# A change to a kernel

A Trainium2 kernel in Tile for eight cores. Each change is traced through the code before it is run; then its result is given, and at the end why.

## The inputs

From the reference program:

~~~python
D_MODEL = 1024
BATCH = 1
SEQ = 256
DEPTH = 2
BLOCK = 128
MLA_HEADS = 8
MLA_NOPE = 64
MLA_ROPE = 32
MLA_V = 64
MLA_Q_RANK = 256
MLA_KV_RANK = 128
ROPE_BASE = 10000.0
CONV_CH = 256
CONV_GROUPS = 4
CONV_WIDTH = 31
SWA_HEADS = 4
SWA_KV_HEADS = 2
SWA_HEAD_DIM = 64
WINDOW = 128
MLA_OUT = MLA_HEADS * MLA_V
SWA_OUT = SWA_HEADS * SWA_HEAD_DIM
D_MIX = MLA_OUT + CONV_CH + SWA_OUT
IN_SPLITS = (MLA_Q_RANK, MLA_KV_RANK, MLA_ROPE, 2 * CONV_CH,
             SWA_HEADS * SWA_HEAD_DIM, SWA_KV_HEADS * SWA_HEAD_DIM, SWA_KV_HEADS * SWA_HEAD_DIM)
D_IN = 256 + 128 + 32 + 512 + 256 + 128 + 128
N_SUBKEYS = 128
N_EXPERTS = N_SUBKEYS * N_SUBKEYS
PEER_HEADS = 8
PEER_QDIM = 256
PEER_TOPK = 16
DN_ALPHA = (2 * DEPTH) ** 0.25
DN_BETA = (8 * DEPTH) ** -0.25
EPS = 1e-6
ADA_SCALE = 0.1
kernel_name = "hybrid_mla_conformer_swa_peer_deepnorm"
_drawn_inputs = setup_float32
def setup_float32(seed: int = 0) -> dict:
    key = jax.random.key(0)
    ks = jax.random.split(key, 32)
    f32 = jnp.float32
    L, D = DEPTH, D_MODEL
    def nrm(k, shape, scale):
        return jax.random.normal(k, shape, f32) * scale
    def gain(k, shape):
        return 1.0 + 0.02 * jax.random.normal(k, shape, f32)
    return {
        "x": nrm(ks[0], (BATCH, SEQ, D), 1.0),
        "c": nrm(ks[1], (BATCH, D), 1.0),
        "w_ada": nrm(ks[2], (L, D, 6 * D), ADA_SCALE * D ** -0.5),
        "b_ada": nrm(ks[3], (L, 6 * D), 0.02),
        "w_in": nrm(ks[4], (L, D, D_IN), D ** -0.5),
        "g_q": gain(ks[5], (L, MLA_Q_RANK)),
        "w_uq": nrm(ks[6], (L, MLA_Q_RANK, MLA_HEADS * (MLA_NOPE + MLA_ROPE)), MLA_Q_RANK ** -0.5),
        "g_kv": gain(ks[7], (L, MLA_KV_RANK)),
        "w_ukv": nrm(ks[8], (L, MLA_KV_RANK, MLA_HEADS * (MLA_NOPE + MLA_V)), MLA_KV_RANK ** -0.5),
        "w_dw": nrm(ks[9], (L, CONV_WIDTH, CONV_CH), CONV_WIDTH ** -0.5),
        "b_dw": nrm(ks[10], (L, CONV_CH), 0.02),
        "g_conv": gain(ks[11], (L, CONV_CH)),
        "b_conv": nrm(ks[12], (L, CONV_CH), 0.02),
        "w_pw": nrm(ks[13], (L, CONV_CH, CONV_CH), CONV_CH ** -0.5),
        "b_pw": nrm(ks[14], (L, CONV_CH), 0.02),
        "sinks": nrm(ks[15], (L, SWA_HEADS), 1.0),
        "w_o": nrm(ks[16], (L, D_MIX, D), DN_BETA * D_MIX ** -0.5),
        "g_ln1": gain(ks[17], (L, D)),
        "b_ln1": nrm(ks[18], (L, D), 0.02),
        "w_pq": nrm(ks[19], (L, D, PEER_HEADS * PEER_QDIM), D ** -0.5),
        "sub_keys": nrm(ks[20], (L, PEER_HEADS, 2, N_SUBKEYS, PEER_QDIM // 2), (PEER_QDIM // 2) ** -0.5),
        "u_tab": nrm(ks[21], (L, N_EXPERTS, D), D ** -0.5),
        "v_tab": nrm(ks[22], (L, N_EXPERTS, D), DN_BETA),
        "g_ln2": gain(ks[23], (L, D)),
        "b_ln2": nrm(ks[24], (L, D), 0.02),
    }
def setup_float32(seed=0):
    import zlib
    import numpy as np
    out = dict(_drawn_inputs(seed))
    spreads = {}
    factors = {'g_q': 4.278, 'g_kv': 3.329, 'g_conv': 2.699, 'b_conv': 3.123, 'sinks': 5.752}
    for name, (base, spread) in spreads.items():
        noise = np.random.default_rng([zlib.crc32(name.encode()), seed]).standard_normal(out[name].shape)
        drawn = base * np.exp(spread * noise) if base else spread * noise
        out[name] = __import__('jax').numpy.asarray(drawn.astype(out[name].dtype))
    for name, factor in factors.items():
        out[name] = (out[name] * factor).astype(out[name].dtype)
    return out
def setup_inputs():
    return {k: jnp.asarray(v).astype(jnp.bfloat16) for k, v in setup_float32(0).items()}
~~~

## The kernel

This version passes the check below. Parts that the changes do not touch are left out, as marked.

~~~python
import math
import ml_dtypes
import numpy as np
import concourse.bass as bass
from concourse import mybir
BF = mybir.dt.bfloat16
F32 = mybir.dt.float32
I32 = mybir.dt.int32
ALU = mybir.AluOpType
ACTF = mybir.ActivationFunctionType
AX = mybir.AxisListType
ALL8 = ("core_a", "core_b", "hbm")
# ... lines 13 to 27 left out
NROWS = 2 * sum(n for _, n in ROWS)
GATE_GROUPS = (0, 3)
def bc(ap, shape):
    return ap.to_broadcast(shape)
class K:
# ... lines 33 to 36 left out
    def consts(self):
# ... lines 38 to 75 left out
        nc.sync.dma_start(out=self.core_t[:], in_=crt[bass.ds(self.pid_sp, 1), :, :].rearrange("o p f -> p (o f)"))
# ... lines 77 to 83 left out
        self.load_wmask = lambda: nc.sync.dma_start(out=self.wmask[:], in_=wmt[bass.ds(self.pid_sp % 2, 1), :, :].rearrange("o p f -> p (o f)"))
# ... lines 85 to 94 left out
    def gate(self, ap):
        i = self.nscr % 32
        self.nscr += 1
        o = self.scr[0:1, 2 * i:2 * i + 1]
        if ap.dtype == BF:
            o = self.scr[0:1, 2 * i:2 * i + 1].bitcast(BF)
        self.nc.sync.dma_start(out=o, in_=ap)
    def load_c(self):
        nc = self.nc
        self.cst = self.sp.tile([128, 4], BF, name="cst")
        nc.sync.dma_start(out=self.cst[:], in_=self.ins["c"][0, :].rearrange("(p q) -> p q", q=4))
    def load_early(self):
        nc, ins = self.nc, self.ins
        st = self.wp.tile([112, 256], BF, name="vstage0", tag="vstage0")
        nc.sync.dma_start(out=st[0:48, :], in_=ins["b_ada"][:, :].rearrange("l (r f) -> (l r) f", f=256))
        nc.sync.dma_start(out=st[48:110, :], in_=ins["w_dw"][:, :, :].rearrange("l w f -> (l w) f"))
        nc.sync.dma_start(out=st[110:112, :], in_=ins["g_q"][:, :])
        self.gkv = self.sp.tile([128, 2], BF, name="gkv")
        nc.sync.dma_start(out=self.gkv[:], in_=ins["g_kv"][:, :].rearrange("l p -> p l"))
        self.vst0 = st
    def load_vectors(self):
        nc, ins, sp = self.nc, self.ins, self.sp
        st = self.wp.tile([NROWS, 256], BF, name="vstage", tag="vstage")
        sk = sp.tile([128, 2, 1], BF, name="sink")
        nc.sync.dma_start(out=sk[:], in_=ins["sinks"][:, bass.ds(self.pid_sp // 2, 1)].partition_broadcast(128))
        self.vst = (st, sk)
        r0 = 0
        for nm, n in ROWS:
            nc.sync.dma_start(out=st[r0:r0 + 2 * n, :], in_=ins[nm][:, :].rearrange("l (r f) -> (l r) f", f=256))
            r0 += 2 * n
    def unpack_early(self):
        nc, sp = self.nc, self.sp
        ps = self.pp.tile([128, 112], F32, name="vps0", tag="a")
        nc.tensor.transpose(ps[:], self.vst0[:].bitcast(F32), self.identf[0:112, 0:112])
        raw = self.wp.tile([128, 112], F32, name="vraw0", tag="vraw0")
        nc.vector.tensor_copy(raw[:], ps[:])
# ... lines 131 to 136 left out
    def unpack_taps(self):
# ... lines 138 to 140 left out
        nc.vector.tensor_copy(wd[:], bc(rb[:, :, 0:1], [128, 62, 2]))
# ... lines 142 to 151 left out
    def unpack_vectors(self):
        nc, sp = self.nc, self.sp
        st, sk = self.vst
        ps = self.pp.tile([128, NROWS], F32, name="vps", tag="a")
        nc.tensor.transpose(ps[:], st[:].bitcast(F32), self.identf[0:NROWS, 0:NROWS])
        raw = self.wp.tile([128, NROWS], F32, name="vraw", tag="vraw")
        nc.vector.tensor_copy(raw[:], ps[:])
# ... lines 159 to 161 left out
        for nm, n in ROWS:
            for l in range(2):
                self.vec[l][nm] = v[:, r0 + l * n:r0 + l * n + n, :].rearrange("p r two -> p (r two)")
# ... lines 165 to 167 left out
        for i, nm in enumerate(("g_ln1", "b_ln1", "g_ln2", "b_ln2")):
            for l in range(2):
                self.vec[l]["a" + nm] = va[:, 8 * i + 4 * l:8 * i + 4 * l + 4, :].rearrange("p r two -> p (r two)")
# ... lines 171 to 176 left out
    def ada_load(self, l, gp):
# ... lines 178 to 180 left out
        for g in range(2):
            nc.sync.dma_start(out=t[:, :, g, :], in_=src[:, :, 2 * gp + g, bass.ds((self.pid_sp // 2) * 256, 256)])
        return t
    def ada_mm(self, t, mine):
        nc = self.nc
        ps = self.pp.tile([128, 4, 2], F32, name="adaps", tag="a")
        for g in range(2):
            for par in range(2):
                for q in range(4):
                    w = t[:, q, g, :].rearrange("p (m two) -> p m two", two=2)[:, :, par]
                    nc.tensor.matmul(ps[:, 2 * g + par, :], lhsT=w, rhs=self.cs[:, q, :], start=(q == 0), stop=(q == 3))
        nc.vector.tensor_reduce(mine, ps[:], AX.X, ALU.add)
    def exchange(self, *jobs):
        tc = self.tc
        with tc.collective(replica_groups=GROUPS, shared_outs=[j[0] for j in jobs], sems=len(jobs)) as cc:
            incs = []
            for k, (dst, src, rp, ra) in enumerate(jobs):
                kw = dict(repeat=rp) if rp else dict(rearrange=ra)
# ... lines 199 to 205 left out
    def silu_c(self):
# ... lines 207 to 209 left out
        nc.vector.tensor_copy(cs[:], self.cst[:])
        nc.vector.tensor_scalar(e[:], cs[:], -80.0, None, ALU.max)
        nc.scalar.activation(e[:], e[:], ACTF.Exp, scale=-1.0)
        nc.vector.tensor_scalar(e[:], e[:], 1.0, None, ALU.add)
# ... lines 214 to 217 left out
        nc.vector.tensor_tensor(self.cs[:, :, 1], cs[:], self.cs[:, :, 0], ALU.subtract)
    def mod_add(self, l, gp, n, every):
        nc = self.nc
        e = every.rearrange("p (cc kh) (g par) -> p cc kh g par", kh=2, par=2)
        for g in range(2 * n):
            gg = 2 * gp + g
            o = self.mod[l][:, gg, :, :]
            nc.vector.tensor_tensor(o, e[:, :, 0, g, :], e[:, :, 1, g, :], ALU.add)
            b = self.vec[l]["b_ada"][:, 8 * gg:8 * gg + 8].rearrange("p (c two) -> p c two", two=2)
            if gg in GATE_GROUPS:
                nc.vector.tensor_tensor(o, o, b, ALU.add)
            else:
                f = o.rearrange("p c two -> p (c two)")
                nc.vector.scalar_tensor_tensor(f, f, 1.0, b.rearrange("p c two -> p (c two)"), ALU.add, ALU.add)
    def modv(self, l, g):
        return self.mod[l][:, g, :, :].rearrange("p c two -> p (c two)")
    def fold(self, g, b, sc1, sh, nm):
        nc = self.nc
        G = self.sp.tile([128, 8], F32, name="G" + nm)
        B = self.sp.tile([128, 8], F32, name="B" + nm)
        nc.gpsimd.tensor_tensor(G[:], g, sc1, ALU.mult)
        nc.gpsimd.tensor_tensor(B[:], b, sc1, ALU.mult)
        nc.gpsimd.tensor_tensor(B[:], B[:], sh, ALU.add)
# ... lines 241 to 257 left out
    def derive_kr(self, copies):
# ... lines 259 to 261 left out
        for copy, (g, o, a, n) in zip(copies, ((0, 0, 384, 32), (1, 0, 400, 16), (1, 16, 384, 16))):
            copy(t4[:, :, g, :, o:o + n], bc(w["lat"][:, :, a:a + n].unsqueeze(2), [128, 8, 4, n]))
        w["kr"] = t[:]
    def load_up_proj(self, l):
        nc, ins, wp, w = self.nc, self.ins, self.wp, self.w
        st = self.up.tile([128, 16, 96], BF, name="w_uqs", tag="ust")
        nc.sync.dma_start(out=st[:], in_=ins["w_uq"][l, :, :].rearrange("(p two) (h n) -> p (two h) n", two=2, n=96))
        w["uqs"] = st
# ... lines 270 to 272 left out
    def derive_uq(self, copy, copy2):
        st = self.w["uqs"]
        t = self.wp.tile([128, 16, 128], BF, name="w_uq", tag="w_uq")
        copy(t[:, :, 0:96], st[:])
        copy2(t[:, :, 96:112], st[:, :, 80:96])
        copy2(t[:, :, 112:128], st[:, :, 64:80])
# ... lines 279 to 291 left out
    def derive_keys(self):
        nc, w = self.nc, self.w
        ps = self.pp.tile([128, 2, 128], BF, name="ksps", tag="a")
        for p in range(2):
            nc.tensor.transpose(ps[:, p, :], w["ks"][:, p, :], self.identb)
        kT = self.wp.tile([128, 2, 128], F32, name="kT", tag="kT")
        nc.scalar.copy(kT[:], ps[:])
        w["kT"] = kT[:]
    def load_w_o(self, l):
        nc, w = self.nc, self.w
        t = self.wp.tile([128, 8, 1024], BF, name="w_o", tag="w_o")
        wo = self.ins["w_o"][l, :, :]
        for m in range(2):
            nc.sync.dma_start(out=t[:, 2 * m:2 * m + 2, :], in_=wo[256 * m:256 * m + 256, :].rearrange("(m p) n -> p m n", p=128))
        nc.sync.dma_start(out=t[:, 4:6, :], in_=wo[768:1024, :].rearrange("(m p) n -> p m n", p=128))
# ... lines 307 to 309 left out
    def make_diag(self, l, par):
# ... lines 311 to 313 left out
        self.nc.vector.tensor_tensor(o, bc(idp.unsqueeze(1), [128, 31, 64, 2]),
                                     bc(self.vec[l]["wdup"].unsqueeze(2), [128, 31, 64, 2]), ALU.mult)
        self.w.setdefault("dg", [None, None])[par] = t
    def u_load(self, l, h):
        st = self.up.tile([128, 2, 1024], BF, name="ust", tag="ust")
        self.nc.sync.dma_start(out=st[:], in_=self.ins["u_tab"][l, 256 * h:256 * h + 256, :].rearrange("(i j) d -> j i d", j=128))
        self.ust[(l, h)] = st
    def u_unit(self, l, h, engines=None):
        nc = self.nc
        if h == 0:
            self.UT = self.tp.tile([128, 4, 16, 128], F32, name="UT", tag="UT")
        st = self.ust.pop((l, h))
        sf = st[:].rearrange("p i d -> p (i d)").bitcast(F32).rearrange("p (i c m) -> p i c m", i=2, c=4)
        evacs = []
        for i in range(2):
            ps = self.pp.tile([128, 4, 128], F32, name="utps", tag="u")
            for c in range(4):
                nc.tensor.transpose(ps[:, c, :], sf[:, i, c, :], self.identf)
            evacs.append(lambda copy, i=i, ps=ps: copy(self.UT[:, :, 2 * h + i, :], ps[:]))
        return evacs
    def bg_pe(self, n):
        self.late = n
    def bg(self, n=1, vector=()):
        for k in range(n):
            if self.bg_queue:
                for i, e in enumerate(self.u_unit(*self.bg_queue.pop(0))):
                    e(self.nc.vector.tensor_copy if i in vector else self.nc.scalar.copy)
    def v_load(self, l, hs):
        if 0 in hs:
            self.V = self.tp.tile([128, 16, 1024], BF, name="V", tag="V")
        for h in hs:
            self.nc.sync.dma_start(out=self.V[:, 2 * h:2 * h + 2, :], in_=self.ins["v_tab"][l, 256 * h:256 * h + 256, :].rearrange("(i j) d -> j i d", j=128))
# ... lines 346 to 352 stand in the diff
        nc.vector.tensor_tensor(x[:, sl], mix, bc(nm["gate"][:, sl].unsqueeze(2), [128, m, 32]), ALU.mult)
        nc.vector.tensor_tensor(x[:, sl], x[:, sl], nm["ax"][:, sl], ALU.add)
        nc.scalar.activation(sq[:, sl], x[:, sl], ACTF.Square)
        if unit:
            self.bg(1)
        nc.vector.tensor_reduce(st[:, k, 0, :], x[:, sl].rearrange("p c t -> p t c"), AX.X, ALU.add)
        nc.vector.tensor_reduce(st[:, k, 1, :], sq[:, sl].rearrange("p c t -> p t c"), AX.X, ALU.add)
        nm["k"] += 1
    def norm_sums(self, nm, k):
        self.nc.tensor.matmul(nm["ps"][:].rearrange("p a t -> p (a t)"), lhsT=self.ones[1024][:], rhs=nm["st"][:, k].rearrange("p a t -> p (a t)"),
                              start=(k == 0), stop=(k == nm["n"] - 1))
    def norm_end(self, nm, G, nbg=0):
        nc, kp, x, ps = self.nc, self.kp, nm["x"], nm["ps"]
        xc = kp.tile([128, 8, 32], F32, name="xc", tag="p1b")
        self.bg_pe(nbg)
        u = kp.tile([128, 8, 32], F32, name="xcg", tag="p1c")
        def between():
            nc.vector.tensor_tensor(xc[:], x[:], bc(ps[:, 0:1, :], [128, 8, 32]), ALU.subtract)
            nc.vector.tensor_tensor(u[:], xc[:], bc(G.unsqueeze(2), [128, 8, 32]), ALU.mult)
        rstd = self.stats(ps, between)
        nc.vector.tensor_tensor(u[:], u[:], bc(rstd[:].unsqueeze(1), [128, 8, 32]), ALU.mult)
        return xc, rstd, u
    def pair(self, u, B):
        nc, kp = self.nc, self.kp
        m = kp.tile([128, 2, 8, 32], BF, name="hm", tag="hm")
        Bb = bc(B.unsqueeze(2), [128, 8, 32])
        nc.vector.tensor_tensor(m[:, 0, :, :], u[:], Bb, ALU.add)
        return m, lambda: (nc.vector.tensor_tensor(u[:], u[:], Bb, ALU.add),
                           nc.vector.tensor_tensor(m[:, 1, :, :], u[:], m[:, 0, :, :], ALU.subtract))
    def scaled(self, xc, rstd, g, b):
        nc = self.nc
        x = self.kp.tile([128, 8, 32], F32, name="ax", tag="ax")
        nc.vector.tensor_tensor(x[:], xc[:], bc(rstd[:].unsqueeze(1), [128, 8, 32]), ALU.mult)
        nc.vector.tensor_tensor(x[:], x[:], bc(g.unsqueeze(2), [128, 8, 32]), ALU.mult)
        nc.vector.tensor_tensor(x[:], x[:], bc(b.unsqueeze(2), [128, 8, 32]), ALU.add)
        return x
    def stats(self, ps, between):
        nc, kp = self.nc, self.kp
        m2 = kp.tile([128, 32], F32, name="m2", tag="m2")
        nc.scalar.activation(m2[:], ps[:, 0, :], ACTF.Square)
        var = kp.tile([128, 32], F32, name="var", tag="var")
        nc.vector.tensor_tensor(var[:], ps[:, 1, :], m2[:], ALU.subtract)
        nc.vector.tensor_scalar(var[:], var[:], 0.0, EPS, ALU.max, ALU.add)
# ... lines 396 to 402 left out
    def scaled_x(self, x):
        ax = self.kp.tile([128, 8, 32], F32, name="ax", tag="ax")
        self.nc.gpsimd.tensor_scalar(ax[:], x[:], ALPHA, None, ALU.mult)
        return ax
    def load_x(self):
        nc = self.nc
        xo = self.up.tile([32, 1024], BF, name="xo", tag="ust")
        nc.sync.dma_start(out=xo[:], in_=self.ins["x"][0, bass.ds(self.pid_sp * 32, 32), :])
        self.xo = xo
    def unpack_x(self):
        nc = self.nc
        xof = self.xo[:].bitcast(F32)
        ps = self.pp.tile([128, 4, 32], F32, name="xops", tag="a")
        for c in range(4):
            nc.tensor.transpose(ps[:, c, :], xof[:, 128 * c:128 * c + 128], self.identf[0:32, 0:32])
        xr = self.kp.tile([128, 4, 32], F32, name="xr", tag="p1a")
        nc.vector.tensor_copy(xr[:], ps[:])
# ... lines 420 to 423 left out
    def mixer(self, l, hm):
        nc, pp, kp, w, v = self.nc, self.pp, self.kp, self.w, self.vec[l]
# ... lines 426 to 428 left out
        def proj(*groups):
            n = 0
            for outs in groups:
                for hl in range(2):
                    for out, cols in outs:
                        for c in range(8):
                            nc.tensor.matmul(out, lhsT=cols(c), rhs=hm[:, hl, c, :], start=(n == 0), stop=(n == 16 * sum(map(len, groups)) - 1))
# ... lines 436 to 448 left out
        def sigmoid1():
            nc.vector.tensor_scalar(e[:], e[:], 1.0, None, ALU.add)
# ... lines 451 to 455 left out
        nc.vector.tensor_tensor(cg[:], pl[:, 0:3, :], bc(v["g3"].unsqueeze(2), [128, 3, 32]), ALU.mult)
        nc.vector.tensor_tensor(sq[:, 2, :], sq[:, 0, :], sq[:, 1, :], ALU.add)
        ch = kp.tile([128, 2, 3, 32], BF, name="ch", tag="ch")
        nc.vector.tensor_copy(ch[:, 0, :, :], cg[:])
        nc.vector.tensor_tensor(ch[:, 1, :, :], cg[:], ch[:, 0, :, :], ALU.subtract)
# ... lines 461 to 467 left out
        s2 = ms[:, 768:1792].rearrange("p (s q t) -> p s q t", s=8, q=4)
        ph = pp.tile([128, 8, 32], F32, name="ph", tag="a")
        for h in range(8):
            for par in range(2):
                for hl in range(2):
                    nc.tensor.matmul(ph[:, h, :], lhsT=w["uq"][:, 8 * par + h, :], rhs=ch[:, hl, par, :], start=(par + hl == 0), stop=(par + hl == 2))
        pk = pp.tile([128, 8, 32], F32, name="pk_", tag="u")
        for h in range(8):
            for hl in range(2):
                nc.tensor.matmul(pk[:, h, :], lhsT=w["ukv"][:, 128 * h:128 * h + 128], rhs=ch[:, hl, 2, :], start=(hl == 0), stop=(hl == 1))
        kr = kp.tile([128, 2, 32], F32, name="kr", tag="kr")
        nc.vector.tensor_tensor(kr[64:128, :, :], pkr[64:128, :, :], ct[64:128, 32:96].rearrange("p (g t) -> p g t", g=2), ALU.mult)
        nc.vector.tensor_tensor(kr[64:128, 0, :], kr[64:128, 0, :], kr[64:128, 1, :], ALU.add)
        nc.scalar.copy(s1[64:128, :, 1, :], bc(kr[64:128, 0:1, :], [64, 8, 32]))
        tq = kp.tile([128, 32], F32, name="tq", tag="tq")
        nc.vector.tensor_tensor(tq[:], ct[:, 0:32], ri[:, 0, :], ALU.mult)
        nc.vector.tensor_tensor(s1[:, :, 0, :], ph[:], bc(tq[:].unsqueeze(1), [128, 8, 32]), ALU.mult)
        rkv = bc(ri[:, 1:2, :], [128, 8, 32])
        nc.vector.tensor_tensor(s1[0:64, :, 1, :], pk[0:64, :, :], rkv[0:64], ALU.mult)
        nc.vector.tensor_tensor(s1[64:128, :, 2, :], pk[64:128, :, :], rkv[64:128], ALU.mult)
        nc.gpsimd.memset(s1[0:64, :, 2, :], 0.0)
        r1 = kp.tile([128, 3, 8, 32], F32, name="r1", tag="r1")
        self.a2a(s1, r1[:], "R p S q t -> S p q R t")
        if l == 0:
            self.gate(s1[64:65, 0, 2, 0:1])
            self.loads(l, 0)
        conv_gate()
        sigmoid0()
        sigmoid1()
        psq = pp.tile([128, 2, 32], F32, name="psq", tag="a")
        proj([(psq[:, m, :], lambda c, m=m: rest[:, c, 512 + 128 * m:640 + 128 * m]) for m in range(2)])
        pcv = pp.tile([128, 2, 32], F32, name="pcv", tag="a")
        proj([(pcv[:, m, :], lambda c, m=m: two(rest[:, c, 0:256], m)) for m in range(2)])
        psk = pp.tile([128, 2, 32], F32, name="psk", tag="a")
        proj([(psk[:, m, :], lambda c, m=m: rest[:, c, 768 + 128 * m:896 + 128 * m]) for m in range(2)])
        for half in range(2):
            for b in range(2):
                o = s2[0:64, :, 0, :].rearrange("p (g x) t -> p g x t", g=2)[:, :, 2 * half + b, :]
                nc.scalar.activation(o, psq[64 * half:64 * half + 64, :, :], ACTF.Copy, scale=ct[64 * half:64 * half + 64, 99 + b:100 + b])
        nc.gpsimd.memset(s2[64:128, :, 0, :], 0.0)
# ... lines 508 to 515 stand in the diff
        gl = kp.tile([128, 2, 2, 64], BF, name="glu", tag="glu")
        xf = kp.tile([128, 64], F32, name="xf", tag="xf")
        nc.vector.tensor_copy(gl[:, :, 0, 32:64], e[:])
# ... lines 519 to 525 stand in the diff
        nc.gpsimd.tensor_copy(xf[:, 32:64], e[:, 1, :])
        self.gate(r2[0:1, 1, 0, 0:1])
        self.loads(l, 1)
        q1 = r1[:, 0, :, :].rearrange("p r t -> p (r t)")
        k1 = r1[:, 1, :, :].rearrange("p r t -> p (r t)")
        at = [None] * 3
        at[1] = self.scores(q1[:, 128:256], k1[:, 0:256], 256, 96 ** -0.5, None, 1)
        at[0] = self.scores(q1[:, 0:128], k1[:, 0:128], 128, 96 ** -0.5, None, 0)
        vv = kp.tile([128, 2, 2, 64], F32, name="vv", tag="vv")
        pv = pp.tile([128, 2, 64], F32, name="pv", tag="a")
        for tb in range(2):
            nc.tensor.transpose(pv[:, tb, :], r1[64:128, 2, 4 * tb:4 * tb + 4, :].rearrange("p r t -> p (r t)"), self.identf[64:128, 64:128])
        self.exps(at[1])
        self.exps(at[0])
        nc.scalar.copy(vv[:], bc(pv[:].unsqueeze(2), [128, 2, 2, 64]))
        if l == 0:
            self.bg()
        self.halo(gl, xf, r2)
        if l == 0:
            self.unpack_vectors()
        wq = kp.tile([64, 128], F32, name="wq", tag="wq")
        nc.vector.tensor_tensor(wq[:].rearrange("p (r t) -> p r t", t=32), r2[0:64, 1:5, 0, :], r2[0:64, 5:9, 0, :], ALU.add)
        self.flip(at[1])
        wk = kp.tile([128, 8, 32], F32, name="wk", tag="p1d")
        nc.scalar.copy(wk[64:128], r2[64:128, 1:9, 1, :])
        at[2] = self.scores(wq[:], r2[0:64, 1:9, 1, :], 256, 64 ** -0.5, v["sink"], 2)
# ... lines 552 to 559 left out
        self.taps(pc, gl, 0, range(16))
        cx = kp.tile([128, 2, 2, 32], F32, name="cx", tag="cx")
        odd = self.taps_pool(l, xf)
        wv = kp.tile([128, 2, 2, 64], F32, name="wv", tag="wv")
        nc.scalar.copy(wv[:], bc(pv2[:].unsqueeze(2), [128, 2, 2, 64]))
        def reduce(k):
            nc.vector.tensor_reduce(cx[:, 0, 1, 16 * k:16 * k + 16], odd[k][:], AX.X, ALU.add)
        self.exps(at[2], (lambda: reduce(0)) if l == 1 else None)
        s3 = ms[:, 0:512].rearrange("p (s q t) -> p s q t", s=8, q=2)
        nc.scalar.activation(s3[:, :, 0, :], po[:].rearrange("p (s t) -> p s t", t=32), ACTF.Copy, scale=ct[:, 96:97])
        if l == 0:
            self.flip(at[2])
            reduce(0)
            reduce(1)
        else:
            reduce(1)
            self.flip(at[2])
        self.taps(pc, gl, 0, range(16, 31))
        po2 = pp.tile([128, 128], F32, name="po2", tag="y")
        self.weigh(at[2], wv, po2[:])
        src = po2[:].rearrange("p (s t) -> p s t", t=32)
        for b in range(2):
            nc.scalar.activation(s3[:, 4 * b:4 * b + 4, 1, :], src, ACTF.Copy, scale=ct[:, 97 + b:98 + b])
        cst = self.conv_mid(l, pc, cx)
        self.s3 = s3
        r3 = kp.tile([128, 2, 8, 32], F32, name="r3", tag="r1")
# ... lines 586 to 611 stand in the diff
        self.mod_add(l, 1, 2, self.everyB[:])
        self.G2B2 = self.fold(v["g_ln1"], v["b_ln1"], self.modv(l, 4), self.modv(l, 3), "2%d" % l)
        return pm
    def scores(self, q, k, n, scale, sink, i):
        nc, pp, kp = self.nc, self.pp, self.kp
        sm = kp.tile([128, 4], F32, name="sm", tag="sm%d" % i)
        ps = pp.tile([128, 256], F32, name="ps%d" % i, tag="a")
        nc.tensor.matmul(ps[:, 0:n], lhsT=q, rhs=k, start=True, stop=False)
        if i == 2:
            nc.tensor.matmul(ps[:], lhsT=self.identb, rhs=self.wmask[:], start=False, stop=True)
        else:
            nc.tensor.matmul(ps[:, n - 128:n], lhsT=self.identb, rhs=self.causal, start=False, stop=True)
        nc.vector.tensor_reduce(sm[:, 0:1], ps[:, 0:n], AX.X, ALU.max)
        if sink is None:
            nc.vector.tensor_scalar(sm[:, 1:2], sm[:, 0:1], -scale, None, ALU.mult)
        else:
            nc.vector.tensor_scalar(sm[:, 1:2], sm[:, 0:1], -scale, sink[1], ALU.mult, ALU.min)
        p = kp.tile([128, n], F32, name="p%d" % i, tag=("p0", "p1a", "p1b")[i])
        return dict(p=p, n=n, i=i, ps=ps, sm=sm, scale=scale, sink=sink)
    def exps(self, a, beside=None):
        nc = self.nc
        p, n, sm, sink = a["p"], a["n"], a["sm"], a["sink"]
        if sink is not None:
            nc.scalar.activation(sm[:, 3:4], sink[0], ACTF.Exp, bias=sm[:, 1:2])
        nc.scalar.activation(p[:], a["ps"][:, 0:n], ACTF.Exp, bias=sm[:, 1:2], scale=a["scale"], accum_out=sm[:, 2:3])
        if beside:
            beside()
        if sink is not None:
            nc.vector.tensor_tensor(sm[:, 2:3], sm[:, 2:3], sm[:, 3:4], ALU.add)
        nc.vector.reciprocal(sm[:, 2:3], sm[:, 2:3])
        nc.vector.tensor_scalar(p[:], p[:], sm[:, 2:3], None, ALU.mult)
    def flip(self, a):
# ... lines 644 to 649 left out
        (nc.scalar.copy if a["i"] == 0 else nc.vector.tensor_copy)(ptb[:], pt[:, 0:m, :])
# ... lines 651 to 653 left out
        for j in range(m):
            self.nc.tensor.matmul(out, lhsT=vv[:, j, :, :].rearrange("p a d -> p (a d)"), rhs=a["ptb"][:, j, :], start=(j == 0), stop=(j == m - 1))
    def halo(self, g, xf, r2):
        eng = self.nc.gpsimd
        src = r2[:, bass.ds(self.pid_pool, 1), 2:4, :].rearrange("p o q t -> p (o q t)").bitcast(BF).rearrange("p (ph t) -> p ph t", t=32)
        eng.tensor_copy(g[:, 0, :, 0:32], src[:, 0:2])
        eng.tensor_tensor(xf[:, 0:32], src[:, 2], src[:, 3], ALU.add)
    def taps(self, pc, g, par, taps):
        for i in taps:
            for hl in range(2):
                self.nc.tensor.matmul(pc[:], lhsT=self.w["dg"][par][:, i, :], rhs=g[:, par, hl, 2 + i:34 + i],
                                      start=(i + hl == 0), stop=(i == 30 and hl == 1))
    def taps_pool(self, l, xf):
        prs = [self.bp.tile([128, 16, 32], F32, name="tapp%d" % k, tag=("p8d", "p8a")[k]) for k in range(2)]
        for pr in prs:
            self.nc.gpsimd.tensor_copy(pr[:, :, 31], bc(self.vec[l]["b_dw"][:, 1:2], [128, 16]))
        for k, pr in enumerate(prs):
            x = xf[:, 2 + 16 * k:34]
            shifted = bass.AP(tensor=x.tensor, offset=x.offset, ap=[list(x.ap[0]), [1, 16], [1, 31]])
            self.nc.gpsimd.tensor_tensor(pr[:, :, 0:31], shifted, bc(self.vec[l]["w_odd"].unsqueeze(1), [128, 16, 31]), ALU.mult)
        return prs
    def conv_mid(self, l, pc, cx):
        nc, pp, kp, v = self.nc, self.pp, self.kp, self.vec[l]
        nc.vector.tensor_scalar(cx[:, 0, 0, :], pc[:], v["b_dw"][:, 0:1], None, ALU.add)
        nc.scalar.activation(cx[:, 1, :, :], cx[:, 0, :, :], ACTF.Square)
        ps = pp.tile([128, 2, 32], F32, name="cps", tag="a")
# ... lines 680 to 686 stand in the diff
        gb = lambda nm: bc(v[nm].unsqueeze(2), [128, 2, 32])
# ... lines 688 to 694 stand in the diff
        return z
    def conv_exp(self, z):
        nc = self.nc
        e2 = self.kp.tile([128, 2, 32], F32, name="ce", tag="ce")
        nc.vector.tensor_scalar(e2[:], z[:], -80.0, None, ALU.max)
        nc.scalar.activation(e2[:], e2[:], ACTF.Exp, scale=-1.0)
        return e2
    def conv_act(self, z, e2):
        nc = self.nc
        nc.vector.tensor_scalar(e2[:], e2[:], 1.0, None, ALU.add)
        nc.vector.reciprocal(e2[:], e2[:])
        nc.vector.tensor_tensor(z[:], z[:], e2[:], ALU.mult)
        sh = self.kp.tile([128, 2, 2, 32], BF, name="csh", tag="csh")
        nc.vector.tensor_copy(sh[:, 0], z[:])
        nc.vector.tensor_tensor(sh[:, 1], z[:], sh[:, 0], ALU.subtract)
        return sh
    def conv_end(self, l, sh):
        nc, pp, kp, w, v = self.nc, self.pp, self.kp, self.w, self.vec[l]
        pw = pp.tile([128, 2, 32], F32, name="pwp", tag="a")
        n = 0
        for m in range(2):
            for par in range(2):
                for hl in range(2):
                    nc.tensor.matmul(pw[:, m, :], lhsT=w["pw"][:, par, :].rearrange("p (m two) -> p m two", two=2)[:, :, m], rhs=sh[:, hl, par, :],
                                     start=(n == 0), stop=(n == 7))
                    n += 1
        of = kp.tile([128, 2, 32], F32, name="of", tag="ce")
        oc = kp.tile([128, 2, 2, 32], BF, name="oc", tag="oc")
        nc.vector.tensor_tensor(of[:], pw[:], bc(v["b_pw"].unsqueeze(2), [128, 2, 32]), ALU.add)
        nc.vector.tensor_copy(oc[:, :, 0, :], of[:])
        nc.vector.tensor_tensor(oc[:, :, 1, :], of[:], oc[:, :, 0, :], ALU.subtract)
        return oc
    def peer(self, l, hi, lo, ax):
        nc, pp, kp, bp, w = self.nc, self.pp, self.kp, self.bp, self.w
        pqs = [pp.tile([128, 256], F32, name="pqq", tag="a") for _ in range(2)]
        for hl, h in enumerate((hi, lo)):
            for p in range(2):
                for c in range(8):
                    nc.tensor.matmul(pqs[p][:], lhsT=w["pq"][:, c, 128 * p:128 * p + 128], rhs=h[:, :, c, :],
                                     start=(c + hl == 0), stop=(c == 7 and hl == 1))
        qT = kp.tile([128, 2, 2, 128], F32, name="qT", tag="r2")
        for p in range(2):
            (nc.scalar.copy if p == 0 else nc.vector.tensor_copy)(qT[:, p, :, :].rearrange("d b (s t) -> d b s t", t=16),
# ... lines 738 to 758 left out
        for p in range(2):
            nc.vector.scalar_tensor_tensor(key[:, p, :, :], psc[:, p, :, :].rearrange("p b n -> p (b n)").bitcast(I32).rearrange("p (b n) -> p b n", n=128), -128,
                                           bc(self.i7[:].unsqueeze(1), [128, 2, 128]), ALU.bitwise_and, ALU.bitwise_or)
# ... lines 762 to 776 left out
        for eng, out, t in ((nc.vector, cand, top), (nc.gpsimd, pay, idx)):
            a_, b_ = t[:, 0:2, :], t[:, 2:4, :]
            eng.tensor_tensor(out[:, :, 0:16], bc(a_[:, :, 0:1], [128, 2, 16]), b_, ALU.add)
            eng.tensor_tensor(out[:, :, 16:31], a_[:, :, 1:16], bc(b_[:, :, 0:1], [128, 2, 15]), ALU.add)
            for (a0, na, b0, nb, off) in ((1, 3, 1, 7, 31), (4, 4, 1, 2, 52)):
                o = out[:, :, off:off + na * nb].rearrange("p h (a b) -> p h a b", b=nb)
                eng.tensor_tensor(o, bc(a_[:, :, a0:a0 + na].unsqueeze(3), [128, 2, na, nb]), bc(b_[:, :, b0:b0 + nb].unsqueeze(2), [128, 2, na, nb]), ALU.add)
# ... lines 784 to 795 left out
        for h in range(2):
            nc.vector.tensor_scalar(cand[:, h, :], cand[:, h, :], sel0[:, h, 15:16], 2.0 ** -13, ALU.subtract, ALU.add)
        nc.vector.tensor_tensor(g1, sel0[:], bc(sel0[:, :, 0:1], [128, 2, 16]), ALU.subtract)
# ... lines 799 to 808 left out
        nc.vector.tensor_scalar(g1, g0, -1.0, 1.0, ALU.mult, ALU.add)
# ... lines 810 to 816 left out
        nc.vector.scalar_tensor_tensor(g0, g0, 1.0, g1, ALU.add, ALU.mult)
        nc.vector.tensor_copy(pk[:, :, 0:2, :].rearrange("p b q k -> p q b k"), it[:, 0:2, :].rearrange("p q (b k) -> p q b k", b=2))
        nc.vector.tensor_reduce(zs[:], g0, AX.X, ALU.add)
        nc.vector.reciprocal(zs[:], zs[:])
        nc.vector.tensor_tensor(pk[:, :, 2, :], g0, bc(zs[:].unsqueeze(2), [128, 2, 16]), ALU.mult)
# ... lines 822 to 838 left out
        io = bc(self.iota2.rearrange("p (n two) -> p n two", two=2).unsqueeze(1), [128, 4, 128, 2])
        sl = lambda t8: slice(4 * t8, 4 * t8 + 4)
        hv = lambda t8, qq: bc(hk[:, qq, 8 * t8:8 * t8 + 8].rearrange("p (g two) -> p g two", two=2).unsqueeze(2), [128, 4, 128, 2])
        def hot(o, t8, qq):
            nc.vector.tensor_tensor(o[:, sl(t8), :, :], io, hv(t8, qq), ALU.is_equal)
        def gated(eng, t8):
            eng.tensor_tensor(oA[:, sl(t8), :, :], oA[:, sl(t8), :, :], hv(t8, 2), ALU.mult)
        def grid(t8):
            for hh in range(2):
# ... lines 848 to 852 left out
                for g in range(2):
                    (nc.vector.tensor_copy if (t8, hh) in ((2, 1), (3, 0)) else nc.scalar.copy)(gs[:, g, :, :, t0:t0 + 4], pg[:].rearrange("p t (s g i) -> p s g i t", g=2, i=8)[:, :, g])
# ... lines 855 to 897 left out
        nm = None
        def collect(lo_, hi_):
# ... lines 900 to 904 left out
            self.norm_part(nm, yp[:], 2 * lo_, m)
        for c in range(4):
            lo_, hi_, (s_, r_) = parts[c]
            for par in range(2):
                py = pp.tile([128, 256], F32, name="py", tag=("y", "u")[par])
                for i in range(16):
                    nc.tensor.matmul(py[:], lhsT=vt[:, i, c, :, par], rhs=ag[:, i, :], start=(i == 0), stop=(i == 15))
                (nc.scalar.copy if par == 0 else nc.vector.tensor_copy)(s_[:, :, 2 * (c - lo_) + par, :], py[:].rearrange("p (s t) -> p s t", t=32))
                if c == 3 and par == 0:
                    nm = self.norm_begin(self.modv(l, 5), ax, 3)
# ... lines 915 to 922 left out
        self.norm_sums(nm, 0)
        collect(3, 4)
        self.norm_sums(nm, 1)
        self.norm_sums(nm, 2)
        return nm
    def run(self):
# ... lines 929 to 933 left out
        with ExitStack() as es:
            for nm in ("cp", "sp", "wp", "kp", "hp", "bp"):
                setattr(self, nm, es.enter_context(tc.sbuf_pool(name=nm, bufs=1)))
# ... lines 937 to 941 left out
                def tile(s, shape, dt, name=None, tag=None):
                    return pool.tile(shape, dt, name=name, tag=tag, bufs=nb[tag])
# ... lines 944 to 947 left out
    def program(self):
        nc, kp = self.nc, self.kp
        nc.scalar.preload_act_table_set("natural_log_exp_and_others")
        self.load_c()
        wa = self.ada_load(0, 0)
        self.consts()
        self.load_x()
        self.load_early()
        self.load_lat(0)
        self.mod = [self.sp.tile([128, 6, 4, 2], F32, name="mod%d" % l) for l in range(2)]
        mineA = self.sp.tile([128, 4], F32, name="mineA")
        everyA = self.sp.tile([128, 8, 4], F32, name="everyA")
        self.silu_c()
        self.ada_mm(wa, mineA[:])
        self.gather(mineA[:], everyA[:])
        self.load_up_proj(0)
        self.load_rest(0, range(4))
        x = self.unpack_x()
        self.unpack_early()
        self.mod_add(0, 0, 1, everyA[:])
        u = kp.tile([128, 8, 32], F32, name="u0", tag="p1c")
        nc.vector.tensor_tensor(u[:], x[:], bc(self.modv(0, 1).unsqueeze(2), [128, 8, 32]), ALU.mult)
        self.derive_kr((nc.scalar.copy, nc.gpsimd.tensor_copy, nc.gpsimd.tensor_copy))
        hm, lo = self.pair(u, self.modv(0, 0))
        lo()
        self.unpack_taps()
        self.make_diag(0, 0)
        self.derive_uq(nc.vector.tensor_copy, nc.gpsimd.tensor_copy)
        ax = self.scaled_x(x)
        self.bg_queue = [(0, h) for h in range(8)]
# ... lines 978 to 988 stand in the diff
            h2m, lo_ops = self.pair(u, self.G2B2[1])
            hi = self.hp.tile([128, 8, 8, 32], BF, name="h2hi", tag="h2hi")
            lo = self.bp.tile([128, 8, 8, 32], BF, name="h2lo", tag="p8a")
            lo_ops()
            self.exchange(*[(t[:].rearrange("p r c t -> p r (c t)"), h2m[:, k, :, :].rearrange("p c t -> p (c t)"), "R p f -> S p R f", None)
                            for k, t in ((0, hi), (1, lo))])
            nc.scalar.preload_act_table_set("gelu_and_others")
            ax = self.scaled(xc, rstd, v["ag_ln1"], v["ab_ln1"])
            self.bg(1, vector=(0, 1))
            self.gate(h2m[0:1, 1, 0, 0:2])
            if l == 0:
                for h in range(6, 8):
                    self.u_load(0, h)
                self.v_load(0, range(5))
            else:
                self.v_load(1, range(3, 8))
            nm = self.peer(l, hi, lo, ax)
            if l == 0:
                self.gate(self.ys[0:1, 1536 + 32:1538 + 32])
                self.load_w_o(1)
                self.load_w_o_conv(1)
                for h in range(2, 4):
                    self.u_load(1, h)
                G, B = self.fold(v["g_ln2"], v["b_ln2"], self.modv(1, 1), self.modv(1, 0), "1")
                xc, rstd, u = self.norm_end(nm, G, 1)
                hm, lo_ops = self.pair(u, B)
                lo_ops()
                ax = self.scaled(xc, rstd, v["ag_ln2"], v["ab_ln2"])
        xc, rstd, u = self.norm_end(nm, v["g_ln2"])
        x2 = kp.tile([128, 8, 32], BF, name="x2", tag="hm")
        jobs = []
        for k in range(2):
            sl = slice(4 * k, 4 * k + 4)
            nc.vector.tensor_tensor(x2[:, sl], u[:, sl], bc(v["b_ln2"][:, sl].unsqueeze(2), [128, 4, 32]), ALU.add)
        for k in range(2):
            om = kp.tile([32, 512], BF, name="om%d" % k, tag=("r2", "r1")[k])
            po = [self.pp.tile([32, 2, 128], BF, name="pout", tag=("u", "y")[par]) for par in range(2)]
            for par in range(2):
                for c in range(2):
                    nc.tensor.transpose(po[par][:, c, :], x2[:, 4 * k + 2 * c + par, :], self.identb)
            omv = om[:].rearrange("t (c m two) -> t c m two", c=2, two=2)
            nc.vector.tensor_copy(omv[:, :, :, 0], po[0][:])
            nc.scalar.copy(omv[:, :, :, 1], po[1][:])
            oe = self.tp.tile([32, 8, 512], BF, name="oe%d" % k, tag=("UT", "V")[k])
            jobs.append((oe[:], om[:], "R p f -> S p R f", None))
        self.exchange(*jobs)
        for k in range(2):
            nc.sync.dma_start(out=self.outs[0][0, :, 512 * k:512 * k + 512].rearrange("(r t) d -> t r d", t=32), in_=jobs[k][0])
    def loads(self, l, k):
        if l == 0:
            if k == 0:
                self.load_wmask()
                self.u_load(0, 0)
                self.load_vectors()
                self.ada_t = [self.ada_load(0, 1)]
                self.load_pw(0)
                self.late_consts()
            if k == 1:
                self.ada_t.append(self.ada_load(0, 2))
# ... lines 1048 to 1054 stand in the diff
                self.u_load(1, 4)
    def beside(self, l):
# ... lines 1057 to 1070 stand in the diff
            self.v_load(1, range(3))
    def send_o(self, l, job):
        self.exchange(job)
        self.gate(self.s3[0:1, 4, 1, 0:1])
        self.loads(l, 2)
    def rest_of_ada(self, l):
        mine = self.sp.tile([128, 8], F32, name="mineB%d" % l)
        self.everyB = self.sp.tile([128, 8, 8], F32, name="everyB%d" % l)
        for n in range(2):
            self.ada_mm(self.ada_t[n], mine[:, 4 * n:4 * n + 4])
        self.gather(mine[:], self.everyB[:])
    def in_peer(self, l, k):
        if l == 1:
            return ()
        if k == 0:
            self.gate(self.pk[0:1, 0, 2, 0:2])
            self.ada_t = [self.ada_load(1, 0)]
            self.v_load(0, range(5, 8))
            self.load_lat(1)
        if k == 1:
            mine = self.sp.tile([128, 4], F32, name="mineC")
            self.everyC = self.sp.tile([128, 8, 4], F32, name="everyC")
            self.ada_mm(self.ada_t[0], mine[:])
            return ((self.everyC[:], mine[:], "R p f -> S p R f", None),)
        if k == 4:
            self.gate(self.gs[0:1, 1, 0, 0, 28:30])
# ... lines 1097 to 1107 left out
        if k == 3:
            for h in range(2):
                self.u_load(1, h)
# ... lines 1111 to 1113 left out
~~~

## The check

Each version is built for the chip and then run in the instruction-level simulator with its race detector on. The run must end, and the outputs must be finite and agree with the reference within bounds. A version can fail by a data race, a semaphore race, a deadlock, NaN or inf, wrong values, a read of memory that it has not written, or a refusal by the build. The simulator fills memory that was never written with NaN and refuses most reads of bytes that still belong to an earlier tile. Tile gives a tile its slot at its first write; tiles of one tag take their slots in the order in which the code first writes them, while other ready work may be reordered; a deadlock over slots is found when the kernel is built.

## Change 1, to the kernel above

~~~diff
--- before.py
+++ after.py
@@ -346,7 +346,7 @@
     def norm_begin(self, gate, ax, n):
         kp = self.kp
         return dict(gate=gate, ax=ax, n=n, k=0, x=kp.tile([128, 8, 32], F32, name="xp", tag="p1d"), sq=kp.tile([128, 8, 32], F32, name="lnsq", tag="p1a"),
-                    st=kp.tile([128, n, 2, 32], F32, name="lnst", tag="lnst%d" % n), ps=self.pp.tile([128, 2, 32], F32, name="lnps", tag="a"))
+                    st=kp.tile([128, 3, 2, 32], F32, name="lnst", tag="lnst"), ps=self.pp.tile([128, 2, 32], F32, name="lnps", tag="a"))
     def norm_part(self, nm, mix, c0, m, unit=False):
         nc, k, x, sq, st = self.nc, nm["k"], nm["x"], nm["sq"], nm["st"]
         sl = slice(c0, c0 + m)
@@ -508,8 +508,7 @@
         for kv in range(2):
             sl = slice(64 * kv, 64 * kv + 64)
             for n in range(2):
-                if (kv, n) != (1, 1):
-                    nc.scalar.copy(s2[64 * n:64 * n + 64, 4 * kv:4 * kv + 4, 1, :], bc(psk[sl, n:n + 1, :], [64, 4, 32]))
+                nc.scalar.copy(s2[64 * n:64 * n + 64, 4 * kv:4 * kv + 4, 1, :], bc(psk[sl, n:n + 1, :], [64, 4, 32]))
         if l == 1:
             self.bg()
         nc.vector.tensor_tensor(e[:], pcv[:], e[:], ALU.mult)
@@ -519,7 +518,6 @@
         nc.vector.tensor_tensor(gl[:, :, 1, 32:64], e[:], gl[:, :, 0, 32:64], ALU.subtract)
         gv = s2[:, :, 2:4, :].rearrange("p s q t -> p s (q t)").bitcast(BF).rearrange("p s (ph t) -> p s ph t", t=32)
         nc.vector.tensor_copy(gv, bc(gl[:, :, :, 32:64].rearrange("p a b t -> p (a b) t").unsqueeze(1), [128, 8, 4, 32]))
-        nc.vector.tensor_copy(s2[64:128, 4:8, 1, :], bc(psk[64:128, 1:2, :], [64, 4, 32]))
         r2 = kp.tile([128, 9, 4, 32], F32, name="r2", tag="r2")
         nc.gpsimd.memset(r2[:, 0, :, :], 0.0)
         self.a2a(s2.rearrange("p s q t -> p s (q t)"), r2[:, 1:9, :, :].rearrange("p r q t -> p r (q t)"), "R p S f -> S p R f")
@@ -586,26 +584,29 @@
         self.send_o(l, (r3[:], s3, None, "R p S q t -> S p q R t"))
         of = kp.tile([128, 6, 32], F32, name="of6", tag="of6")
         rp = r3[:, 0, :, :].rearrange("p (m two) t -> p m two t", two=2)
-        def sums():
-            nc.vector.tensor_tensor(of[:, 0:4, :], rp[:, :, 0, :], rp[:, :, 1, :], ALU.add)
-            nc.vector.tensor_reduce(of[:, 4:6, :], r3[:, 1, :, :].rearrange("p (m r) t -> p m t r", r=4), AX.X, ALU.add)
-        z = self.conv_norm(l, cst, lambda: None)
+        pool = nc.gpsimd
+        rw = r3[:, 1, :, :].rearrange("p (m r) t -> p m r t", r=4)
+        hw = kp.tile([128, 2, 2, 32], F32, name="hw", tag="glu")
+        pool.tensor_tensor(of[:, 0:4, :], rp[:, :, 0, :], rp[:, :, 1, :], ALU.add)
+        pool.tensor_tensor(hw[:], rw[:, :, 0:2, :], rw[:, :, 2:4, :], ALU.add)
+        pool.tensor_tensor(of[:, 4:6, :], hw[:, :, 0, :], hw[:, :, 1, :], ALU.add)
+        oh = kp.tile([128, 2, 6, 32], BF, name="oh", tag="oh")
+        pool.tensor_copy(oh[:, 0, :, :], of[:])
+        pool.tensor_tensor(oh[:, 1, :, :], of[:], oh[:, 0, :, :], ALU.subtract)
+        z = self.conv_norm(l, cst)
         e2 = self.conv_exp(z)
-        sums()
-        oh = kp.tile([128, 2, 6, 32], BF, name="oh", tag="oh")
-        nc.vector.tensor_copy(oh[:, 0, :, :], of[:])
-        nc.vector.tensor_tensor(oh[:, 1, :, :], of[:], oh[:, 0, :, :], ALU.subtract)
         self.beside(l)
         sh = self.conv_act(z, e2)
-        pm = pp.tile([128, 8, 32], F32, name="pmix", tag="a")
+        pm = [pp.tile([128, 4, 32], F32, name="pmix%d" % k, tag="a") for k in range(2)]
         wo = w["o"].rearrange("p k (c m two) -> p k c m two", c=4, two=2)
         n = 0
-        for ds, js in ((range(4), range(6)), (range(4, 8), range(6)), (range(8), range(6, 8))):
-            for d in ds:
+        for k, js in ((0, range(6)), (1, range(6)), (0, range(6, 8)), (1, range(6, 8))):
+            for d in range(4 * k, 4 * k + 4):
                 for j in js:
                     for hl in range(2):
                         rhs = oh[:, hl, j, :] if j < 6 else oc[:, j - 6, hl, :]
-                        nc.tensor.matmul(pm[:, d, :], lhsT=wo[:, j, d // 2, :, d % 2], rhs=rhs, start=(n == 0), stop=(n == 127))
+                        nc.tensor.matmul(pm[k][:, d - 4 * k, :], lhsT=wo[:, j, d // 2, :, d % 2], rhs=rhs,
+                                         start=((d % 4, j, hl) == (0, 0, 0)), stop=((d % 4, j, hl) == (3, 7, 1)))
                         n += 1
             if n == 48:
                 oc = self.conv_end(l, sh)
@@ -680,7 +681,7 @@
         for par in range(2):
             nc.tensor.matmul(ps[:], lhsT=self.ones[256][:], rhs=cx[:, :, par, :], start=(par == 0), stop=(par == 1))
         return cx, ps
-    def conv_norm(self, l, cst, then):
+    def conv_norm(self, l, cst):
         nc, pp, kp, w, v = self.nc, self.pp, self.kp, self.w, self.vec[l]
         cx, ps = cst
         z = kp.tile([128, 2, 32], F32, name="cz", tag="cz")
@@ -688,7 +689,6 @@
         def between():
             nc.vector.tensor_tensor(z[:], cx[:, 0, :, :], bc(ps[:, 0:1, :], [128, 2, 32]), ALU.subtract)
             nc.vector.tensor_tensor(z[:], z[:], gb("g_conv"), ALU.mult)
-            then()
         rstd = self.stats(ps, between)
         nc.vector.tensor_tensor(z[:], z[:], bc(rstd[:].unsqueeze(1), [128, 2, 32]), ALU.mult)
         nc.vector.tensor_tensor(z[:], z[:], gb("b_conv"), ALU.add)
@@ -978,11 +978,13 @@
         for l in range(2):
             v = self.vec[l]
             mix = self.mixer(l, hm)
-            nm = self.norm_begin(self.modv(l, 2), ax, 1)
-            self.norm_part(nm, mix[:], 0, 8, unit=True)
+            nm = self.norm_begin(self.modv(l, 2), ax, 2)
+            self.norm_part(nm, mix[0][:], 0, 4)
+            self.norm_part(nm, mix[1][:], 4, 4, unit=True)
             if l == 0:
                 self.derive_keys()
             self.norm_sums(nm, 0)
+            self.norm_sums(nm, 1)
             xc, rstd, u = self.norm_end(nm, self.G2B2[0], 2)
             if l == 0:
                 self.u_load(0, 5)
@@ -1048,7 +1050,6 @@
                 self.load_w_o(0)
             if k == 2:
                 self.load_w_o_conv(0)
-                self.u_load(0, 1)
         else:
             if k == 1:
                 self.ada_t = [self.ada_load(1, n) for n in range(1, 3)]
@@ -1057,14 +1058,15 @@
         self.rest_of_ada(l)
         if l == 0:
             self.gate(self.everyB[0:1, 0, 0:1])
+            self.u_load(0, 1)
             self.load_keys(0)
             self.u_load(0, 2)
             for h in range(3, 5):
                 self.u_load(0, h)
         else:
+            self.gate(self.everyB[0:1, 0, 0:1])
             for h in range(5, 7):
                 self.u_load(1, h)
-            self.gate(self.everyB[0:1, 0, 0:1])
             self.derive_keys()
             self.bg(1)
             self.u_load(1, 7)
~~~

### Trace

1. The hunks, in order.
- `norm_begin`: `st` becomes `[128, 3, 2, 32]` under one tag `lnst`, replacing a tag per `n`.
- psk copies: the `(1, 1)` quarter returns to the scalar loop, and the vector copy into `s2[64:128, 4:8, 1, :]` goes.
- After `send_o`: `sums()` is replaced by Pool work on `of`, `rw`, `hw` (tag `glu`) and `oh`. `conv_norm` loses its callback.
- `pm` becomes two PSUM tiles of tag `a`, with new loop headers and start/stop flags.
- `conv_norm`: the `then` argument and call go.
- `program` body: two `norm_part` calls of 4 chunks, `n=2`, two `norm_sums`.
- `loads`/`beside`: `u_load(0, 1)` moves from `loads(0, 2)` to after the gate in `beside`; for l=1 the gate moves ahead of the `u_load`s.

2. `lnst`. The mixer norm has n=2: `norm_part` writes k=0 then k=1 and `norm_sums` reads exactly those, with stop at `k == nm["n"] - 1` = 1. The peer norm has n=3 and reads 0, 1, 2. Could the never-written third row of the n=2 tile be read? `rhs=nm["st"][:, k]` takes only k=0 and k=1, so it is not. The tag alternates n=2, n=3, n=2, n=3; each tile's last reader is a `norm_sums` matmul that precedes the next `norm_begin`, so one slot suffices.

3. psk copy. With kv=1, n=1: source `psk[64:128, 1:2, :]` broadcast to `[64, 4, 32]`, destination `s2[64:128, 4:8, 1, :]`, ScalarE reading PSUM and writing SBUF. The four trips cover (rows 0-63, 64-127) by (s 0-3, 4-7), so every byte of q=1 is written before the a2a. The removed vector copy wrote the same bytes; no coverage is lost.

4. The Pool block, operand by operand. `r3` is `kp.tile([128, 2, 8, 32], F32)`, SBUF, so `r3[:, 1, :, :]` is `[128, 8, 32]`. First operation: `rp` is `p m two t` with m=4, so each of `rp[:, :, 0, :]` and `rp[:, :, 1, :]` is `[128, 4, 32]`, matching `of[:, 0:4, :]`. All operands are in SBUF, which Pool may reach. That line closes.

5. Second operation: `rw = r3[:, 1, :, :].rearrange("p (m r) t -> p m t r", r=4)`. With 8 = m·r and r=4, m=2; the result order is p, m, t, r, so the shape is `[128, 2, 32, 4]`. Then `rw[:, :, 0:2, :]` slices the third axis, which is t: shape `[128, 2, 2, 4]`. Likewise `rw[:, :, 2:4, :]` is `[128, 2, 2, 4]`, tokens 2 and 3. The output `hw[:]` is `[128, 2, 2, 32]`. Does some reading make these agree? The inputs hold 2·2·4 = 16 elements per partition and the output 2·2·32 = 128. The last dims are 4 and 32, neither is 1, and no `bc` stands on the line.

6. Is the transposed order perhaps intended by another line? The removed code used the same string with `AX.X`, where the reduced innermost axis is r, of 4; the result `[128, 2, 32]` fitted `of[:, 4:6, :]`. The new code halves r as though it were the third axis, yet the string places it last. The third operation, `hw[:, :, 0, :]` plus `hw[:, :, 1, :]` into `of[:, 4:6, :]`, is `[128, 2, 32]` throughout and is consistent with `hw` alone. So the elementwise add into `hw` has two 16-element inputs for a 128-element output. An elementwise instruction cannot pair these. A builder comparing operand shapes refuses it; if one did not, tokens 0 to 3 only would enter the sum, and 112 elements of `hw` would lack a source. The Trainium skill on DVE scalar operands does state, for VectorE, that a program writing fewer elements than its destination promises hangs; for GpSimd the skill does not say.

7. `hw` under tag `glu`: 2·2·32·4 = 512 bytes, against `gl` of 2·2·64·2 = 512 bytes, so no growth. `gl` is last read by `self.taps(pc, gl, 0, range(16, 31))`, which stands before `hw` in the code and does not depend on it. The next layer's `gl` comes after `hw`'s last read in `pool.tensor_tensor(of[:, 4:6, :]...`. No cycle follows.

8. `oh` is written by Pool: row 0 is the BF16 cast of `of`, row 1 the difference, as before. Both are SBUF, and the dtypes are those the vector version used.

9. `pm` pair. Each tile is 4·32·4 = 512 bytes in its own bank. Trips: k=0, d=0..3, j=0..5, hl=0..1 gives 4·6·2 = 48, so `n == 48` fires `conv_end` after the first group and `oc` exists before j=6. The second group ends at 96, the third at 112, the fourth at 128. Start fires at (0,0,0): d=0 in group one, d=4 in group two, each the first matmul in its bank. By the PSUM page that clears bits for the whole bank, and the other columns then overwrite on first touch and add afterwards. Stop at (3, 7, 1) is the last matmul of each tile. First writes under tag `a` run pm0, `pwp`, pm1. The buffer count of `a` is in left-out lines; the printed code already keeps `psq`, `pcv` and `psk` open together.

10. `norm_part(nm, mix[0][:], 0, 4)` and `(…, 4, 4)`: slices 0:4 and 4:8 of `x`, `sq`, `gate` and `ax`, each matching a `[128, 4, 32]` tile. `st[:, 0]` and `st[:, 1]` are summed by two accumulating matmuls, so the mean over 1024 channels is complete at k=1.

11. Loads. `u_load(0, 1)` must precede the pop of (0, 1). The first printed layer-0 `bg()` pops (0, 0); the `unit=True` norm part pops the next, after `beside(0)` has run inside the mixer. `self.ust` has its key by then on the printed lines. For l=1, `everyB` is written by `self.rest_of_ada(l)` just before the moved gate, so the gate reads written bytes.

12. `conv_norm(l, cst)` matches its new signature, and `between` no longer names `then`; the only printed caller was changed with it.

13. Weighing: the norm, PSUM and load changes hold on the printed lines. The add into `hw` takes `[128, 2, 2, 4]` operands for a `[128, 2, 2, 32]` output on every schedule and in layer 0 already, before anything runs. The expected first failure is a refusal of that instruction while the kernel is being built; wrong values would be the outcome only if mismatched shapes were let through.

Verdict before the run: the build refuses it (chance of passing: 4 in 100).

### Result

The version passed the check.

## Why change 1 passed

A near version was refused by the build:

~~~text
ValueError: Not enough space for pool "tp" with 64 kb per partition, max_allocated=0 in MemoryType.SB. There was 63.28125 kb per partition left
Pool allocated at kernel.py:1072
~~~

From that version to this one:

~~~diff
--- before.py
+++ after.py
@@ -347,5 +347,5 @@
         kp = self.kp
         return dict(gate=gate, ax=ax, n=n, k=0, x=kp.tile([128, 8, 32], F32, name="xp", tag="p1d"), sq=kp.tile([128, 8, 32], F32, name="lnsq", tag="p1a"),
-                    st=kp.tile([128, n, 2, 32], F32, name="lnst", tag="lnst%d" % n), ps=self.pp.tile([128, 2, 32], F32, name="lnps", tag="a"))
+                    st=kp.tile([128, 3, 2, 32], F32, name="lnst", tag="lnst"), ps=self.pp.tile([128, 2, 32], F32, name="lnps", tag="a"))
     def norm_part(self, nm, mix, c0, m, unit=False):
         nc, k, x, sq, st = self.nc, nm["k"], nm["x"], nm["sq"], nm["st"]
@@ -587,5 +587,5 @@
         pool = nc.gpsimd
         rw = r3[:, 1, :, :].rearrange("p (m r) t -> p m r t", r=4)
-        hw = kp.tile([128, 2, 2, 32], F32, name="hw", tag="hw")
+        hw = kp.tile([128, 2, 2, 32], F32, name="hw", tag="glu")
         pool.tensor_tensor(of[:, 0:4, :], rp[:, :, 0, :], rp[:, :, 1, :], ALU.add)
         pool.tensor_tensor(hw[:], rw[:, :, 0:2, :], rw[:, :, 2:4, :], ALU.add)
~~~

The place closest to breaking was SBUF space. The near version split the mixer norm in two, so with `tag="lnst%d" % n` it had two tags: `lnst2` of 2·2·32·4 = 512 bytes and `lnst3` of 768, 1280 in all. It also gave `hw` its own tag, another 512 bytes. The original kernel held 256 + 768 = 1024 bytes of `lnst` and no `hw`, so the near version grew by 768. Its message asks for 64 KiB and finds 63.28125, a shortage of 736 bytes.

In this version `lnst` is one slot of 768 bytes and `hw` takes `gl`'s slot, 512 bytes against 512. That returns 512 + 512 = 1024 bytes, leaving 288 spare where `tp` is allocated; by the same count the original had 32 there.

Sharing is safe. Row 2 of the n=2 tile is never read, each norm's sums precede the next norm, and `gl`'s last reader, `self.taps(pc, gl, 0, range(16, 31))`, precedes `hw`. Tile orders the reuse of a slot.

The fold is sound: `"p (m r) t -> p m r t"` gives `[128, 2, 4, 32]`, and each slice is `[128, 2, 2, 32]`, as `hw` is. The rule on space comes from the message, tag sharing from the language.

On a chip. No chip run of this version is shown, and a pass in the simulator leaves that open.

The trace in hindsight. The forecast was wrong. Step 5 went wrong: it quoted `rw` as `"p (m r) t -> p m t r"`, but the added line reads `rw = r3[:, 1, :, :].rearrange("p (m r) t -> p m r t", r=4)`. With r third, `rw[:, :, 0:2, :]` has 2·2·32 = 128 elements per partition, equal to `hw`. The 16-element and 112-element figures are therefore false.

Step 6 then called the string the same as the removed one; only the removed `tensor_reduce` line has `p m t r`, because it reduces the innermost axis. Comparing the `-` and `+` lines shows the difference. Step 13 rested on this alone.

Steps 2 and 7 closed the two slot reuses correctly, but neither asked why the tags were merged. No step set 1024 bytes of `lnst` before against 768 after, or noted that a separate `hw` would cost 512. The other steps hold on the printed lines.

To carry over. When a reduction is rewritten as slices and adds, copy the added rearrange string from its own line and derive each slice's shape from it. When an added buffer shares an old tag, check both the bytes the sharing avoids and the old tile's last reader.
